# A change to a kernel

A Trainium2 kernel in raw Bass. Each change is traced through the code before it is run; then its result is given, and at the end why.

## The inputs

From the reference program:

~~~python
D_MODEL = 1024
BATCH = 1
SEQ = 256
DEPTH = 2
N_MIXERS = 4
N_PER_MIXER = tuple((DEPTH - m + N_MIXERS - 1) // N_MIXERS for m in range(N_MIXERS))
PLE_DIM = 256
ROPE_THETA = 10000.0
EPS = 1e-6
Q_BLOCK = 128
D_FF = (-((-8 * D_MODEL) // 3) + 255) // 256 * 256
GLA_HEADS = 4
GLA_DK = D_MODEL // 2
GLA_DV = D_MODEL
GLA_HK = GLA_DK // GLA_HEADS
GLA_HV = GLA_DV // GLA_HEADS
GLA_RANK = 16
GLA_TAU = 16.0
GLA_CHUNK = 64
GLA_IN = 2 * GLA_DK + 2 * GLA_DV + 2 * GLA_RANK
DIFF_HEAD_DIM = 64
DIFF_HEADS = D_MODEL // (2 * DIFF_HEAD_DIM)
DIFF_IN = 3 * D_MODEL
SSD_D_INNER = 2 * D_MODEL
SSD_HEAD_DIM = 64
SSD_HEADS = SSD_D_INNER // SSD_HEAD_DIM
SSD_GROUPS = 8
SSD_STATE = 128
SSD_CONV = 5
SSD_CHUNK = 128
SSD_CONV_DIM = SSD_D_INNER + 2 * SSD_GROUPS * SSD_STATE
SSD_IN = SSD_D_INNER + SSD_CONV_DIM + 2 * SSD_HEADS
DIL_PAIRS = ((128, 1), (512, 4), (2048, 16))
DIL_GROUPS = len(DIL_PAIRS)
DIL_HEADS = 16
DIL_HEAD_DIM = 64
DIL_WIDTH = DIL_HEADS * DIL_HEAD_DIM
def setup_inputs(seed=0):
    out = dict(first_inputs(seed))
    for name, value in second_inputs(seed + 1).items():
        if name != "x":
            out[name + "_2"] = value
    return out
def setup_inputs(seed=0):
    import zlib
    import numpy as np
    out = dict(_drawn_inputs(seed))
    spreads = {}
    factors = {'ple_norm': 4.369,
     'gla_b_gate_f': 8.0,
     'gla_b_gate_b': 8.0,
     'diff_lam_q1': 4.683,
     'diff_lam_k1': 6.922,
     'diff_lam_q2': 3.745,
     'diff_lam_k2': 6.36,
     'norm_g_2': 4.069,
     'q_norm_g_2': 8.0,
     'k_norm_g_2': 8.0}
    for name, (base, spread) in spreads.items():
        noise = np.random.default_rng([zlib.crc32(name.encode()), seed]).standard_normal(out[name].shape)
        drawn = base * np.exp(spread * noise) if base else spread * noise
        out[name] = jnp.asarray(drawn.astype(out[name].dtype))
    for name, factor in factors.items():
        out[name] = (out[name] * factor).astype(out[name].dtype)
    return out
~~~

## The kernel

This version passes the check below. Parts that the changes do not touch are left out, as marked.

~~~python
import math
from contextlib import ExitStack
import numpy as np
import concourse.bass as bass
from concourse import mybir
from concourse.alu_op_type import AluOpType as ALU
F32 = mybir.dt.float32
F32R = mybir.dt.float32r
U32 = mybir.dt.uint32
ACT = mybir.ActivationFunctionType
AXX = mybir.AxisListType.X
P = 128
SEQ, D = 256, 1024
TT = SEQ // P
KT = D // P
NW = 512
EPS = 1e-6
FF = (-((-8 * D) // 3) + 255) // 256 * 256
FKT = FF // P
FT = FF // 256
# ... lines 21 to 28 left out
DF_H, DF_HD = 8, 64
LAMBDA_INIT = 0.8 - 0.6 * math.exp(-0.3)
MB_H, MB_HD = 16, 64
CONV_K = 3
IN, OUT = KT // 2, [KT // 4] * 4
# ... lines 34 to 51 left out
for _n in TILES:
    END.append(END[-1] + _n)
UNITS = END[-1]
# ... lines 55 to 61 stand in the diff
PIECES = ("gla0 q0", "gla0 q1", "gla1 q0", "gla1 q1", "mix0 h1", "mix0 q0", "mix0 q1", "ple0 q0", "ple0 q1", "gate0 t0", "gate0 t1", "df q1", "mix1 h1", "mix1 q0", "mix1 q1", "ple1 q0", "ple1 q1", "gate1 t0", "gate1 t1",
          "cv q0", "cv q1", "mb h1", "mb q0", "mb q1")
GATE_ORDER = ((0, 0), (0, 1), (1, 0), (0, 2), (0, 3))
# ... lines 65 to 158 left out
C_NORM, C_GLA, C_DF, C_QG, C_KG, C_CONV, N_COLS = 0, 64, 66, 67, 68, 69, 69 + KT * CONV_K
K_ID, K_TRI, K_MASK, K_COS, K_SIN, K_DIST, N_CONST = 0, 128, 384, 640, 768, 896, 896 + 384
R_GQ, R_GK, R_LAM, N_ROWS = 0, 128, 256, 512
T_BANKS = (4, 5, 6, 7)
# ... lines 163 to 168 left out
class Count:
    def __init__(self, sem):
        self.sem, self.value = sem, {}
    def up(self, name, by=1):
        self.value[name] = self.value.get(name, 0) + by
        return self.value[name]
    def wait(self, eng, name, value):
        if value > 0:
            eng.wait_ge(self.sem(name), value)
def build(nc, stream, x, p, cols_d, rows_d, consts_d, wgate_d, out):
    ctx = ExitStack()
    with ctx:
        def sb(name, shape, dt=F32, scope=ctx):
            return scope.enter_context(nc.sbuf_tensor(name, shape, dt))
        sems = {}
        def sem(name):
            if name not in sems:
                sems[name] = ctx.enter_context(nc.semaphore(name))
            return sems[name]
        bank = [ctx.enter_context(nc.psum_tensor(f"bank{b}", [P, NW], F32)) for b in range(8)]
# ... lines 189 to 194 left out
        X = (sb("x_hi", [P, KT, SEQ], F32R), sb("x_lo", [P, KT, SEQ], F32R))
        Y = (sb("y_hi", [P, KT, SEQ], F32R), sb("y_lo", [P, KT, SEQ], F32R))
        PT = (sb("p_hi", [P, 2, SEQ], F32R), sb("p_lo", [P, 2, SEQ], F32R))
        p_tok = sb("p_tok", [P, 2, TT, PLE])
        cols = sb("cols", [P, N_COLS])
# ... lines 200 to 208 left out
        ident = consts[:, K_ID:K_ID + P]
# ... lines 210 to 221 left out
        warm, zR = gr[:, 0, 0:SEQ], gr[:, 0, SEQ:2 * SEQ]
# ... lines 223 to 225 left out
        wz = sb("gla_wz", [P, KT, 2, 2 * GLA_R], F32R, scope=s)
# ... lines 227 to 253 left out
        dsq65 = sb("df_sq", [P, TT, 8, DF_HD + 1], scope=s)
# ... lines 255 to 270 left out
        dsq = dsq65[:, :, :, :].rearrange("p t a e -> p t (a e)")
# ... lines 272 to 275 left out
        cu = sb("cv_u", [P, 2, SEQ + CONV_K - 1], scope=s)
# ... lines 277 to 282 left out
        msq65 = sb("mb_sq", [P, TT, 8, MB_HD + 1], scope=s)
        mzT = msq65[:, 0, :, :].rearrange("p a e -> p (a e)")[:, 0:NW]
        mT = sb("mb_qkT", [P, 2, KT, SEQ], scope=s)
        mv = sb("mb_v", [P, TT, D], scope=s)
        mz = sb("mb_z", [P, TT, D], scope=s)
        moT = sb("mb_oT", [P, KT, SEQ], scope=s)
# ... lines 289 to 292 left out
        mss = sb("mb_ss", [P, 3, TT * 8], scope=s)
        mstat = sb("mb_stat", [P, 2, 4], scope=s)
        msum = sb("mb_sum", [P, TT, MB_H], scope=s)
        mrec = sb("mb_rec", [P, TT, MB_H], scope=s)
        s.close()
        O_BANK = (4, 7, 4, 7)
        X_BANK = (4, 5)
        S_BANK = ((4, 5), (6, 7))
        GLA_EDGE = (0, 3)
        DF_Y_BANK = (7, 7, 4, 5)
        DF_T_BANK = (7, 6)
        def p_parts(n, k):
# ... lines 305 to 323 left out
        def gla_gain(kt):
            return cols[:, C_GLA + kt % 2:C_GLA + kt % 2 + 1]
# ... lines 326 to 329 left out
        ffn_dram = nc.dram_tensor("ffn_blocks", (2 * FT, P, NW), F32, kind="Internal").ap()
        block = ctx.enter_context(nc.Block())
        def layer(n):
# ... lines 333 to 344 stand in the diff
                sp.dma_start(wg[32 * g:32 * g + GLA_R, :], wgate_d[g // 2 * GLA_R:(g // 2 + 1) * GLA_R, at])\
                    .then_inc(sem("wg_in"), 16)
                sp.dma_start(wg[32 * g + GLA_R:32 * g + GLA_R + 1, :], wgate_d[32:33, at]).then_inc(sem("wg_in"), 16)
# ... lines 348 to 351 left out
            for tile in PAIRED + (DF_IN,):
                for n, (t, k) in enumerate(order_of(tile)):
                    SOURCE[END[tile] + n] = END[tile] + (KT // 2) * t + k
# ... lines 355 to 358 left out
            def fetch(lo, hi):
                for n in range(lo, hi):
# ... lines 361 to 364 left out
                    sp.wait_ge(sem(f"raw{n % PACE}"), 16 * (n // PACE))
                    sp.dma_start(raw[:, n % SLOTS, :], stream[SOURCE[n]]).then_inc(sem(f"raw{n % PACE}"), 16)
            def middle(n, tin):
                for t in range(FT):
# ... lines 369 to 372 left out
                    c.up(f"ffn_out{par}", 16)
# ... lines 374 to 416 left out
            fetch(PACE, 2 * PACE + 1)
            fetch(2 * PACE + 1, SLOTS + 3)
# ... lines 419 to 466 left out
        def _(pool):
            c = Count(sem)
            def step(ins):
                ins.then_inc(sem("pool_step"), 1)
                c.wait(pool, "pool_step", c.up("pool_step"))
            def power(src, mean, dst, n, scale, eps=EPS):
# ... lines 473 to 478 left out
            def df_tables():
                cos = consts[:, K_COS:K_COS + 2 * DF_HD].rearrange("p (t e) -> p t e", t=TT)
                sin = consts[:, K_SIN:K_SIN + 2 * DF_HD].rearrange("p (t e) -> p t e", t=TT)
                half = DF_HD // 2
# ... lines 483 to 485 left out
                gk = rows[:, R_GK:R_GK + 2 * DF_HD]
                step(nc.gpsimd.tensor_scalar(gk, gk, DF_HD ** 0.5, 0.0, ALU.mult, ALU.add))
                for w in range(2):
                    for m in range(2):
                        g = rows[:, (R_GQ, R_GK)[w] + m * DF_HD:(R_GQ, R_GK)[w] + (m + 1) * DF_HD]
                        lo, hi = m * DF_HD, (m + 1) * DF_HD
                        nc.gpsimd.tensor_tensor(rot[:, w, 0, :, lo:hi], cos, g.unsqueeze(1).to_broadcast([P, TT, DF_HD]),
                                                ALU.mult)
                        nc.gpsimd.tensor_tensor(rot[:, w, 1, :, lo:lo + half], sin[:, :, 0:half],
                                                g[:, half:DF_HD].unsqueeze(1).to_broadcast([P, TT, half]), ALU.mult)
                        nc.gpsimd.tensor_tensor(rot[:, w, 1, :, lo + half:hi], sin[:, :, half:DF_HD],
                                                g[:, 0:half].unsqueeze(1).to_broadcast([P, TT, half]), ALU.mult)\
                            .then_inc(sem("df_rot"), 1)
            step(nc.gpsimd.memset(ident, 0.0))
            nc.gpsimd.affine_select(ident, ident, pattern=[[-1, P]], compare_op=ALU.not_equal, fill=1.0, base=0,
                                    channel_multiplier=1).then_inc(sem("ident"), 1)
            nc.gpsimd.memset(neg_half[:, :], -0.5).then_inc(sem("pool_step"), 1)
            c.wait(pool, "pool_step", c.up("pool_step"))
# ... lines 504 to 567 left out
        def _(act):
# ... lines 569 to 571 left out
            def split_to(end):
                for u in range(pos[0], min(end, UNITS)):
                    c.wait(act, f"raw{u % PACE}", 16 * (u // PACE + 1))
# ... lines 575 to 578 left out
            def lhs_hi(dst, gain, banks, kt0=None):
                kt0 = 2 * (banks[0] - T_BANKS[0]) if kt0 is None else kt0
                for n, b in enumerate(banks):
                    c.wait(act, "lhs_filled", c.up("lhs_filled"))
# ... lines 583 to 586 left out
                    last.then_inc(sem("lhs_hi"), 1)
            def norm_gain(j):
                return lambda kt: cols[:, C_NORM + j * KT + kt:C_NORM + j * KT + kt + 1]
# ... lines 590 to 596 left out
            def mixer_lhs(j, dst, out):
                split_to(END[out + 4] - 1 + AHEAD + 1)
                lhs_hi(dst, norm_gain(j), (4,))
                squares(j, 0)
                pair_hi(norm_gain(j), dst, f"mix{(j - 1) // 3} h1", 2)
# ... lines 602 to 604 left out
            def second_hi(j, dst, name, base):
                split_to(base + 8)
                for q in range(2):
                    pair_hi(norm_gain(j), dst, f"{name} q{q}", 4 + 2 * q)
# ... lines 609 to 613 left out
            def square(j, half, t):
# ... lines 615 to 617 left out
                c.up("stats")
            def next_lhs(j, dst, tile):
                first = tile + 1
                split_to(END[first] + 2 + AHEAD)
                lhs_hi(dst, norm_gain(j), (4,))
                squares(j, 0)
                split_to(END[first + 1] + 1 + AHEAD)
                pair_hi(norm_gain(j), dst, "mb h1", 2)
                squares(j, 1)
                second_hi(j, dst, "mb", END[first + 1])
            def evacuate(tile, j, dst, width, signal, func=ACT.Copy, scale=None):
                act.wait_ge(sem("rstd"), j + 1)
                c.wait(act, "w_used", done_at(tile))
# ... lines 631 to 636 stand in the diff
            def head_squares(tile, j, sq, n, sig_ss, signal):
                for k in range(TT):
                    if n:
                        act.wait_ge(sem(sig_ss), TT * (n - 1) + k + 1)
                    A(sq[:, k, :, 0:DF_HD], bank[2 * (tile % 2) + k][:, :].rearrange("p (a e) -> p a e", a=8), ACT.Square,
# ... lines 642 to 647 left out
            A(wz[:, :, 0, :], raw[:, 0, 0:Z_COLS].rearrange("p (k n) -> p k n", k=KT), ACT.Copy)\
                .then_inc(sem("w_hi"), 1)
            pos[0] = 2
            act.wait_ge(sem("cols_in"), 16)
            c.up("lhs_filled")
            for n in range(1, KT // 2):
                split_to(n + 2 if n < 3 else n + 1)
# ... lines 655 to 660 stand in the diff
            def gla_tile(t):
                half = slice((t - 3) // 2 * NW, ((t - 3) // 2 + 1) * NW)
                if t == 3:
# ... lines 664 to 668 left out
            for u, step, arg in gla_order("act"):
# ... lines 670 to 692 left out
                elif step == "out":
                    act.wait_ge(sem("gla_head"), arg + 1)
                    for t in range(TT):
# ... lines 696 to 698 left out
                        c.up("gla_sq")
                elif step == "yhi":
                    pair_hi(gla_gain, Y, f"gla{arg // 2} q{arg % 2}", 2 * arg)
            def ffn(n, src):
# ... lines 703 to 705 left out
                def tile(t):
                    split_to(done_at(t) + AHEAD)
                    c.wait(act, "w_used", done_at(t))
                    for k in range(TT):
                        A(sg[:, (t - tin) % 2, k, :], bank[2 * (t % 2) + k][:, 0:256], ACT.Silu,
                          scale=rstd[:, j, k:k + 1]).then_inc(sem("ffn_silu"), 1)
                        c.up("ffn_silu")
# ... lines 713 to 727 left out
                for kt in range(4):
                    A(src[0][:, kt, :].rearrange("p (t i b) -> p t i b", t=TT, b=B),
                      hland[:, :, :].rearrange("p i (k t b) -> p k t i b", k=4, t=TT)[:, kt], ACT.Copy,
                      scale=norm_gain(j)(kt)).then_inc(sem("h_hi"), 1)
# ... lines 732 to 734 left out
                pair_hi(norm_gain(j), src, f"ple{n} q0", 4)
                pair_hi(norm_gain(j), src, f"ple{n} q1", 6)
                A(spare[:, n:n + 1], cols[:, 0:1], ACT.Sigmoid)
                act.wait_ge(sem("rstd"), j + 1)
                for half in range(2):
# ... lines 740 to 748 left out
                    if half == 0:
                        split_to(END[t + 2] + 2 + AHEAD)
                        squares(j + 1, 0)
                        for k in range(TT):
                            act.wait_ge(sem(f"g_land{k}"), 16 * turn(f"gate{n} t{k}"))
                            for kt in range(4):
                                last = A((Y if src is X else X)[0][:, kt, k * P:(k + 1) * P].rearrange("p (i b) -> p i b", b=B),
                                         sland[:, k, :, kt * B:(kt + 1) * B], ACT.Copy, scale=norm_gain(j + 1)(kt))
# ... lines 757 to 759 left out
                if n == 0:
                    lhs_hi(Y, norm_gain(j + 1), (6,))
                squares(j + 1, 1)
                if n == 0:
                    split_to(END[DF_IN] + 2 + AHEAD)
                    pair_hi(norm_gain(j + 1), Y, "df q1", 6)
                if n == 1:
                    second_hi(j + 1, X, "cv", END[CV_IN] - 1)
            ffn(0, X)
            def df_tile(t):
# ... lines 770 to 774 left out
                head_squares(DF_IN + t, 3, dsq65, t, "df_ss", "df_sq")
# ... lines 776 to 800 left out
            def df_out(hd):
# ... lines 802 to 812 left out
                A(osq[:, :, 2 * (n % 2):2 * (n % 2) + 2, P], dstat[:, 2 * n:2 * n + 2, 8:10].rearrange("p a q -> p q a"),
                  ACT.Square, scale=by * EPS ** 0.5).then_inc(sem("df_osq"), 1)
# ... lines 815 to 913 left out
        def _(dve):
# ... lines 915 to 917 left out
            def split_to(end):
                for u in range(pos[0], min(end, UNITS)):
                    c.wait(dve, "w_hi", u + 1)
                    V.tensor_tensor(wlo[:, u % SLOTS, :], raw[:, u % SLOTS, :],
                                    whi[:, u % RING, :].bitcast(F32), ALU.subtract).then_inc(sem("w_lo"), 1)
                pos[0] = max(pos[0], min(end, UNITS))
            def lhs_lo(dst, gain, banks, kt0=None):
                kt0 = 2 * (banks[0] - T_BANKS[0]) if kt0 is None else kt0
                for n, b in enumerate(banks):
                    c.wait(dve, "lhs_hi", c.up("lhs_hi"))
                    kt = kt0 + 2 * n
                    if gain is None:
                        V.tensor_tensor(dst[1][:, kt:kt + 2, :], bank[b][:, :].rearrange("p (k s) -> p k s", k=2),
                                        dst[0][:, kt:kt + 2, :].bitcast(F32), ALU.subtract)\
                            .then_inc(sem("lhs"), 1)
                        continue
                    for k in range(2):
                        last = V.scalar_tensor_tensor(dst[1][:, kt + k, :], bank[b][:, k * SEQ:(k + 1) * SEQ],
                                                      gain(kt + k), dst[0][:, kt + k, :].bitcast(F32),
                                                      ALU.mult, ALU.subtract)
                    last.then_inc(sem("lhs"), 1)
            def norm_gain(j):
                return lambda kt: cols[:, C_NORM + j * KT + kt:C_NORM + j * KT + kt + 1]
# ... lines 941 to 957 left out
            def pair_lo(gain, dst, name, kt0):
                n = piece(name)
                for k in range(2):
                    kt = kt0 + k
                    dve.wait_ge(sem("g_hi"), 2 * n + k + 1)
                    for t in range(TT):
                        at = slice(t * P, (t + 1) * P)
                        part = landed(name).rearrange("p i (k t b) -> p k t i b", k=2, t=TT)[:, k, t]
                        last = V.scalar_tensor_tensor(dst[1][:, kt, at].rearrange("p (i b) -> p i b", b=B), part,
                                                      gain(kt),
                                                      dst[0][:, kt, at].bitcast(F32).rearrange("p (i b) -> p i b", b=B),
                                                      ALU.mult, ALU.subtract)
# ... lines 970 to 973 left out
            def second_lo(j, dst, name, base):
                split_to(base + 8)
                for q in range(2):
                    pair_lo(norm_gain(j), dst, f"{name} q{q}", 4 + 2 * q)
                dve.wait_ge(sem("g_lhs"), piece(f"{name} q1") + 1)
            def parts_out(out, j, dst):
# ... lines 980 to 982 left out
                lhs_lo(dst, norm_gain(j), (4,))
# ... lines 984 to 986 left out
                pair_lo(norm_gain(j), dst, name + " h1", 2)
                pair_blk(name + " q1", news, 6, False)
                second_lo(j, dst, f"mix{(j - 1) // 3}", END[out + 4])
            V.memset(warm[:, :], 0.0).then_inc(sem("warm"), 1)
# ... lines 991 to 996 left out
            dve.wait_ge(sem("ident"), 1)
            dve.wait_ge(sem("gla_spread"), 1)
            for part in (0, 32):
                for d in range(2):
                    V.tensor_copy(spread[part:part + 32, d * 64:(d + 1) * 64].rearrange("p (t n) -> p t n", t=TT)[:, :, 0:GLA_R],
                                  ident[part:part + 32, part + d * GLA_R:part + (d + 1) * GLA_R].unsqueeze(1)
                                  .to_broadcast([32, TT, GLA_R])).then_inc(sem("gla_spread"), 1)
# ... lines 1004 to 1011 stand in the diff
                lhs_lo(X, norm_gain(0), (T_BANKS[n],))
                if n == 0:
                    dve.wait_ge(sem("w_hi"), 1)
                    V.tensor_tensor(wlo[:, 1, :], raw[:, 1, :], whi[:, 1, :].bitcast(F32), ALU.subtract)\
                        .then_inc(sem("w_lo"), 1)
                    pos[0] = 2
                    dve.wait_ge(sem("w_hi"), 2)
                    V.tensor_tensor(wz[:, :, 1, :], raw[:, 0, 0:Z_COLS].rearrange("p (k n) -> p k n", k=KT),
                                    wz[:, :, 0, :].bitcast(F32), ALU.subtract).then_inc(sem("w_lo"), 1)
# ... lines 1021 to 1072 left out
            for u, step, arg in gla_order("dve"):
                split_to(u + 1 if step in ("zT", "z4") else u + AHEAD - 2 if step == "tile" else u + AHEAD)
                if step == "zT":
                    dve.wait_ge(sem("rstd"), 1)
                    for t in range(TT):
                        V.tensor_scalar(gtmp[:, t, 0:P], ident, rstd[:, 0, t:t + 1], None, ALU.mult)\
# ... lines 1079 to 1098 left out
                elif step == "gates":
                    for g in range(4):
                        dve.wait_ge(sem("gla_pre"), g + 1)
                        V.tensor_scalar(gtmp[:, g, :].bitcast(U32), bank[T_BANKS[g]][:, :].bitcast(U32), 0x80000000, None,
                                        ALU.bitwise_or).then_inc(sem("gla_abs"), 1)
                elif step == "ln":
                    for g in (2 * arg, 2 * arg + 1):
                        dve.wait_ge(sem("gla_ln"), g + 1)
                        V.scalar_tensor_tensor(la4[:, g, :], bank[T_BANKS[g]][:, :], 0.0, gtmp[:, g, :],
                                               ALU.min, ALU.subtract).then_inc(sem("gla_la"), 1)
# ... lines 1109 to 1128 left out
            parts_out(GLA_OUT, 1, X)
            def ffn(n, src):
                tin, tout, tple = layer(n)
                j = 3 * n + 1
                def product(t):
                    split_to(done_at(t) + AHEAD)
                    for k in range(TT):
                        c.wait(dve, "ffn_silu", c.up("ffn_silu"))
# ... lines 1137 to 1141 left out
                        c.up("ffn_mid")
                    blocks(t)
                def blocks(t):
# ... lines 1145 to 1150 left out
                    c.up(f"ffn_out{par}", 16)
# ... lines 1152 to 1157 left out
                def parts(t, kt, at):
# ... lines 1159 to 1163 left out
                    c.wait(dve, f"ffn_land{par}", c.up(f"ffn_land{par}", 16))
                    V.tensor_scalar(rows_of(0), src_ap, 1.0, None, ALU.mult).then_inc(sem("ffn_hi"), 1)
                    c.wait(dve, "ffn_hi", c.up("ffn_hi"))
                    V.tensor_tensor(rows_of(1), src_ap, rows_of(0).bitcast(F32), ALU.subtract)\
# ... lines 1168 to 1179 left out
                for k in range(2):
                    dve.wait_ge(sem("pT_hi"), 2 * n + k + 1)
                    V.tensor_tensor(PT[1][:, k, :].rearrange("p (t i b) -> p t i b", t=TT, b=B), p_parts(n, k),
                                    PT[0][:, k, :].bitcast(F32).rearrange("p (t i b) -> p t i b", t=TT, b=B),
                                    ALU.subtract).then_inc(sem("pT"), 1)
# ... lines 1185 to 1191 left out
                for kt in range(4):
                    dve.wait_ge(sem("h_hi"), 4 * n + kt + 1)
                    for t in range(TT):
                        at = slice(t * P, (t + 1) * P)
                        last = V.scalar_tensor_tensor(src[1][:, kt, at].rearrange("p (i b) -> p i b", b=B), h_parts(kt, t),
                                                      norm_gain(j)(kt),
                                                      src[0][:, kt, at].bitcast(F32).rearrange("p (i b) -> p i b", b=B),
                                                      ALU.mult, ALU.subtract)
# ... lines 1200 to 1213 left out
                pair_lo(norm_gain(j), src, f"ple{n} q0", 4)
                pair_lo(norm_gain(j), src, f"ple{n} q1", 6)
                for half in range(2):
# ... lines 1217 to 1232 left out
                    dst = Y if src is X else X
                    if half == 0:
                        split_to(END[t + 2] + 2 + AHEAD)
                        for k in range(TT):
                            for kt in range(4):
                                dve.wait_ge(sem("g_hi"), 2 * piece(f"gate{n} t{k}") + kt // 2 + 1)
                                at = slice(k * P, (k + 1) * P)
                                last = V.scalar_tensor_tensor(dst[1][:, kt, at].rearrange("p (i b) -> p i b", b=B),
                                                              sland[:, k, :, kt * B:(kt + 1) * B], norm_gain(j + 1)(kt),
                                                              dst[0][:, kt, at].bitcast(F32).rearrange("p (i b) -> p i b", b=B),
                                                              ALU.mult, ALU.subtract)
                                if k == 1 and kt % 2 == 1:
                                    last.then_inc(sem("g_lhs"), 1)
                    elif n == 0:
                        pair_blk("df q1", 12 * n + 10, 6, True)
                        split_to(END[DF_IN] + AHEAD)
                        lhs_lo(dst, norm_gain(j + 1), (6,))
                        split_to(END[DF_IN] + 2 + AHEAD)
                        pair_lo(norm_gain(j + 1), dst, "df q1", 6)
                    else:
                        second_blk("cv", 12 * n + 10)
                        second_lo(j + 1, dst, "cv", END[CV_IN] - 1)
# ... lines 1255 to 1261 stand in the diff
            dve.wait_ge(sem("df_lam"), 1)
            V.tensor_reduce(lam[:, 0:2], do[:, 0, 0:2 * DF_HD].rearrange("p (a e) -> p a e", a=2), AXX, ALU.add)\
# ... lines 1264 to 1296 left out
            def df_lambda():
                dve.wait_ge(sem("df_lamexp"), 1)
                V.tensor_tensor(lam[:, 4:5], lam[:, 3:4], lam[:, 2:3], ALU.subtract).then_inc(sem("df_lam"), 1)
                dve.wait_ge(sem("df_lam"), 3)
                V.tensor_scalar(lam[:, 5:6], lam[:, 4:5], LAMBDA_INIT, None, ALU.subtract).then_inc(sem("df_lam"), 1)
# ... lines 1302 to 1329 left out
            def df_y(n):
                dve.wait_ge(sem("df_orstd"), n + 1)
                dve.wait_ge(sem("df_o"), n + 1)
                o4 = do[:, :, n * SEQ:(n + 1) * SEQ].rearrange("p q (a e) -> p q a e", a=2)
                f4 = dss[:, 2, 4 * n:4 * n + 4].rearrange("p (q a) -> p q a", q=TT)
# ... lines 1335 to 1341 stand in the diff
                    head_sums(arg, dsq65, dss, "df_sq", "df_ss", "df_rstd")
                elif step in ("rope", "more"):
                    df_rope(arg, step == "more")
# ... lines 1345 to 1355 left out
                elif step == "norm":
                    df_y(arg)
                elif step == "pair":
# ... lines 1359 to 1365 stand in the diff
                    c.wait(dve, "cv_act", c.up("cv_act"))
                    for m in range(2):
                        src = bank[2 * (t % 2) + k][:, (1 - m) * P:(2 - m) * P]
# ... lines 1369 to 1371 left out
                    c.up("cv_prod")
            def conv_blocks(t):
# ... lines 1374 to 1378 left out
                c.up(f"cv_out{par}", 16)
            def conv_parts(t, blk, at, last=False):
                par = (t - CV_IN) % 2
                split_to(at + AHEAD)
                if last:
                    dve.wait_ge(sem("cv_T_filled"), 1)
                    part = [bank[T_BANKS[par]][:, m * SEQ:(m + 1) * SEQ].rearrange("p (t i b) -> p t i b", t=TT, b=B)
                            for m in range(2)]
                else:
                    c.wait(dve, f"cv_land{par}", c.up(f"cv_land{par}", 16))
                    part = [cland[:, par, :, :].rearrange("p i (m t b) -> p m t i b", m=2, t=TT)[:, m] for m in range(2)]
                def tap(k):
                    return cols[:, bass.ds(blk * CONV_K + (C_CONV + k), 1)]
                def step(ins):
                    ins.then_inc(sem("cv_step"), 1)
                    c.wait(dve, "cv_step", c.up("cv_step"))
                step(V.tensor_copy(cu[:, par, CONV_K - 1:].rearrange("p (t i b) -> p t i b", t=TT, b=B), part[0]))
                step(V.tensor_scalar(cc[:, 0, :], cu[:, par, 0:SEQ], tap(0), None, ALU.mult))
                step(V.scalar_tensor_tensor(cc[:, 1, :], cu[:, par, 1:SEQ + 1], tap(1), cc[:, 0, :],
                                            ALU.mult, ALU.add))
                step(V.scalar_tensor_tensor(cc[:, 2, :], cu[:, par, 2:SEQ + 2], tap(2), cc[:, 1, :],
                                            ALU.mult, ALU.add))
                step(V.tensor_tensor(*(cc[:, n, :].rearrange("p (t i b) -> p t i b", t=TT, b=B) for n in (3, 2)), part[1],
                                     ALU.mult))
# ... lines 1403 to 1409 stand in the diff
                conv_product(t)
                conv_blocks(t)
                conv_parts(t - 1, t - 1 - CV_IN, END[t + 1] + (3 if t == CV_IN + 1 else 1))
# ... lines 1413 to 1421 left out
            split_to(END[CV_OUT] + 6 + AHEAD)
            lhs_lo(X, norm_gain(7), (4,))
            residual(CV_OUT + 1, 1)
# ... lines 1425 to 1434 stand in the diff
                if hd >= 2:
                    dve.wait_ge(sem("mb_exp"), TT * (hd - 1))
# ... lines 1437 to 1453 left out
            def mb_zn(g):
# ... lines 1455 to 1459 left out
                V.tensor_tensor(z4, z4, mrec[:, :, 4 * g:4 * g + 4].unsqueeze(3).to_broadcast([P, TT, 4, MB_HD]),
# ... lines 1461 to 1473 left out
            def mb_ylo(g):
                for k in (2 * g, 2 * g + 1):
                    dve.wait_ge(sem("mb_yhi"), k + 1)
                    V.tensor_tensor(Y[1][:, k, :], moT[:, k, :], Y[0][:, k, :].bitcast(F32), ALU.subtract)\
                        .then_inc(sem("mb_lhs"), 1)
            for u, step, arg in mb_order("dve"):
                split_to(u + AHEAD)
                if step == "sums":
                    head_sums(arg, msq65, mss, "mb_sq", "mb_ss", "mb_rstd")
# ... lines 1483 to 1503 left out
                dve.wait_ge(sem("last"), n + 1)
# ... lines 1505 to 1507 left out
        def _(pe):
            c = Count(sem)
            T = nc.tensor
            free = {}
            def place(w, u):
                return u % (RING if w is whi else SLOTS)
            def claim(b):
                if b in free:
                    c.wait(pe, *free[b])
            UPPER = {"lhs": ("lhs_hi", 1), "mb_lhs": ("mb_yhi", 1), "cv_lhs": ("cv_step", 6), "ffn_lhs": ("ffn_hi", 1)}
            def product(tile, lhs, signal, kt0=0, need=None, hooks=(), beside=None, part=None,
# ... lines 1519 to 1522 left out
                for k in range(n) if only is None else (only,):
# ... lines 1524 to 1531 left out
                    fresh = None if need is None else need[kt0 // 2 + k]
# ... lines 1533 to 1535 left out
                        pe.wait_ge(sem("x_first"), 1)
# ... lines 1537 to 1544 left out
                    if turned:
                        turned_unit(u, pair, k, kt0 + 2 * k, lhs, upper, fresh, n, inside)
                        continue
                    if u == UNITS - 1:
                        last_unit(u, pair, k, kt0 + 2 * k, lhs, n)
# ... lines 1550 to 1552 left out
                    for turn, (t, kk, i) in enumerate(order):
# ... lines 1554 to 1559 left out
                        last = T.matmul(bank[pair + t][:, :],
                                        lhs[a][:, kt, t * P:(t + 1) * P],
# ... lines 1562 to 1565 left out
                if signal is not None:
                    for t in range(TT):
                        free[pair + t] = (signal, c.up(signal))
            def last_unit(u, pair, k, kt, lhs, n):
                c.wait(pe, "w_lo", u + 1)
                for m, (t, lo, hi) in enumerate(LAST):
# ... lines 1572 to 1574 left out
                    for kk in range(2):
                        for i, a, w in ((0, 0, whi), (1, 0, wlo), (2, 1, whi)):
                            last = T.matmul(bank[b][:, 0:hi - lo], lhs[a][:, kt + kk, t * P:(t + 1) * P],
                                            w[:, place(w, u), kk * NW + lo:kk * NW + hi],
                                            start=t == 1 and kk == i == 0, stop=kk == 1 and i == 2)
                    last.then_inc(sem("last"), 1)
            def turned_unit(u, pair, k, kt, lhs, upper, fresh, n, inside):
                for i, a, w in ((0, 0, whi), (2, 1, whi), (1, 0, wlo)):
# ... lines 1583 to 1588 left out
                    for kk in range(2):
# ... lines 1590 to 1592 left out
                        for hd in range(GLA_H):
                            last = T.matmul(bank[pair + hd // 2][:, hd % 2 * SEQ:(hd % 2 + 1) * SEQ],
                                            w[:, place(w, u), kk * NW + hd * P:kk * NW + (hd + 1) * P], lhs[a][:, kt + kk, :],
# ... lines 1596 to 1598 left out
            def lhs_T(src, banks, kt0=None):
                need = []
                kt0 = 2 * (banks[0] - T_BANKS[0]) if kt0 is None else kt0
                for n, b in enumerate(banks):
                    claim(b)
                    for k in range(2):
                        for t in range(TT):
                            kt = kt0 + 2 * n + k
                            last = T.transpose(bank[b][:, k * SEQ + t * P:k * SEQ + (t + 1) * P],
                                               src[:, t, kt * P:(kt + 1) * P], ident)
                    last.then_inc(sem("lhs_filled"), 1)
                    free[b] = ("lhs", c.up("lhs"))
                    need.append(free[b])
                return need
# ... lines 1613 to 1616 left out
            def first_tiles(tile, lhs, signal, need, beside=None):
                for n, (t, k) in enumerate(order_of(tile)):
                    product(tile + t, lhs, signal if k == 3 else None, need=need if t == 0 else None,
# ... lines 1620 to 1623 left out
            def parts(tile, lhs, need, beside, version=None):
                got = []
                for n, (t, k) in enumerate(((0, 0), (1, 0), (0, 1), (1, 1))):
                    product(tile + t, lhs, None, part=0, need=need if t == 0 else None, beside=beside,
                            only=k, at=END[tile] + n)
                for t in range(2):
                    hooks = [(1, lambda: got.extend(h_T(0, version)))] if version and t == 1 else ()
                    product(tile + 2 + t, lhs, "h_new", kt0=4, part=1, need=need if t == 0 else None, beside=beside,
                            hooks=hooks)
                return got
            def chained(tile, lhs, signal, version, need=None, hooks=()):
                got = []
                product(tile, lhs, signal, need=need, hooks=hooks)
                product(tile + 1, lhs, signal, hooks=[(2, lambda: got.extend(h_T(0, version)))])
                return got
            pe.wait_ge(sem("warm"), 1)
            for n in range(WARM):
                last = T.matmul(bank[1][:, 0:SEQ], warm[:, 0:P], warm[:, :], start=True, stop=True)
            last.then_inc(sem("w_used"), 1)
            pe.wait_ge(sem("ident"), 1)
# ... lines 1644 to 1652 stand in the diff
                pe.wait_ge(sem("w_lo"), 2)
                pe.wait_ge(sem("lhs"), KT // 2)
                for kt in range(KT):
                    for a in range(2):
                        last = T.matmul(bank[6][0:4 * GLA_R, 0:SEQ], wz[:, kt, :, :].rearrange("p i n -> p (i n)"),
                                        X[a][:, kt, :], start=kt == a == 0, stop=kt == KT - 1 and a == 1)
                last.then_inc(sem("gla_z_filled"), 1)
                free[6] = ("gla_zT", 1)
            def z_factors():
                pe.wait_ge(sem("gla_diag"), 3)
                claim(4)
                for t in range(TT):
                    last = T.matmul(bank[4][:, t * P:(t + 1) * P], gtmp[:, 2, 0:P],
                                    gtmp[:, t, 0:P], start=True, stop=True)
                last.then_inc(sem("gla_factors"), 1)
                free[4] = ("gla_zT", 1)
            def z_spread():
# ... lines 1670 to 1673 left out
                T.matmul(bank[5][:, 0:SEQ], spread[:, :], zT[:, :], start=True, stop=True)\
                    .then_inc(sem("gla_z4_filled"), 1)
                free[5] = ("gla_z4", 1)
            def pre_gates():
                pe.wait_ge(sem("gla_z4"), 1)
                pe.wait_ge(sem("wg_in"), 8 * 16)
                for g in range(4):
                    claim(T_BANKS[g])
                for k in range(2):
                    for g in range(4):
                        r, hd = slice(32 * g, 32 * g + GLA_R + 1), 2 * (g % 2) + k
                        last = T.matmul(bank[T_BANKS[g]][:, k * SEQ:(k + 1) * SEQ], wg[r, hd * P:(hd + 1) * P], zR[r, :],
                                        start=True, stop=True)
                        if k == 1:
                            last.then_inc(sem("gla_pre"), 1)
                            free[T_BANKS[g]] = ("gla_la", g + 1)
            def gla_cross(d):
# ... lines 1691 to 1694 left out
                for hd in range(GLA_H):
                    last = T.matmul(bank[b][:, hd * P:(hd + 1) * P], kD[:, d, hd * SEQ + GLA_C:hd * SEQ + 3 * GLA_C],
                                    qEE[:, d, hd * P:(hd + 1) * P], start=True, stop=True)
                last.then_inc(sem("gla_cross_filled"), 1)
                free[b] = ("gla_cross", d + 1)
            def gla_scores(t):
                pe.wait_ge(sem("gla_gated"), 6)
                for d in range(2):
                    claim(S_BANK[t][d])
                    for hd in range(GLA_H):
                        for half in range(2):
                            at = slice(hd * SEQ + t * P + half * GLA_C, hd * SEQ + t * P + (half + 1) * GLA_C)
                            to = hd * P + half * GLA_C
                            T.matmul(bank[S_BANK[t][d]][half * GLA_C:(half + 1) * GLA_C, to:to + GLA_C],
                                     kE[:, d, at], qE[:, d, at], start=True, stop=True, skip_group_check=True)
                pe.wait_ge(sem("gla_kD"), 6)
                for hd in range(GLA_H):
                    for d in range(2):
# ... lines 1713 to 1715 left out
                        last = T.matmul(bank[S_BANK[t][d]][key:key + GLA_C, hd * P + query:hd * P + query + GLA_C],
                                        kD[:, d, k0:k0 + GLA_C], qE[:, d, q0:q0 + GLA_C],
                                        start=True, stop=True, skip_group_check=True)
                        if hd == GLA_H - 1:
                            last.then_inc(sem("gla_scores"), 1)
                            free[S_BANK[t][d]] = ("gla_probs", TT * t + d + 1)
            def gla_o(hd):
# ... lines 1723 to 1727 left out
                for t in range(TT):
                    at = slice(t * GLA_HV, (t + 1) * GLA_HV)
                    T.matmul(bank[b][:, at], probs[:, t, hd * P:(hd + 1) * P],
# ... lines 1731 to 1733 left out
                    last = T.matmul(bank[b][:, at], cross[:, 1 - t, hd * P:(hd + 1) * P],
                                    gv[:, 1 - t, hd * GLA_HV:(hd + 1) * GLA_HV], start=False, stop=True)
                last.then_inc(sem("gla_head"), 1)
                free[b] = ("gla_y", 2 * hd + 2)
# ... lines 1738 to 1756 left out
            product(GLA_IN + 1, X, "gla_in", need=need, beside=gla_beside, turned=True,
                    inside=lambda u: x_T(u) if u < KT // 2 else None)
            product(GLA_IN + 2, X, "gla_in", beside=gla_beside, turned=True)
            for t in range(3, 7):
                product(GLA_IN + t, X, "gla_in", beside=gla_beside)
            got = parts(GLA_OUT, Y, gla_halves, gla_beside, 1)
            def ffn(n, src, got):
                tin, tout, tple = layer(n)
                other = Y if src is X else X
# ... lines 1766 to 1770 left out
                need = [("ffn_lhs", FT * n + k + 1) for k in range(FT)]
                product(tout, M, "h_new", need=need)
# ... lines 1773 to 1775 left out
                for at, (t, k) in enumerate(GATE_ORDER):
                    product(tple + t, PT if t else src, "ple_gated" if t else "ple_sig" if k == 3 else None,
                            need=[("pT", 2 * (n + 1))] if t else more2, only=k, at=END[tple] + at)
# ... lines 1779 to 1783 left out
                c.up("h_new", 4)
                return half1
            half = ffn(0, X, got)
# ... lines 1787 to 1978 left out
def _constants():
    i = np.arange(P)
    same = (i[:, None] // GLA_C) == (i[None, :] // GLA_C)
    up = same & (i[:, None] <= i[None, :])
# ... lines 1983 to 1994 left out
def kernel(**inputs):
# ... lines 1996 to 2013 left out
    cols = np.concatenate(
# ... lines 2015 to 2032 left out
~~~

## The check

Each version is built for the chip and then run in the instruction-level simulator with its race detector on. The run must end, and the outputs must be finite and agree with the reference within bounds. A version can fail by a data race, a semaphore race, a deadlock, NaN or inf, wrong values, a read of memory that it has not written, or a refusal by the build. The simulator fills memory that was never written with NaN and refuses most reads of bytes that still belong to an earlier tile.

## Change 1, to the kernel above

~~~diff
--- before.py
+++ after.py
@@ -55,7 +55,7 @@
 Z_COLS = 2 * GLA_R * KT
 PACE, SLOTS, RING = 4, 12, 8
 Z_AT = 4
-WARM, KEEP = 4, 2
+WARM = 3
 AHEAD = 6
 PAIRED = (FFN_IN0, FFN_IN1, CV_IN, MB_IN)
 LAST = ((0, 0, NW), (1, 0, NW // 2), (1, NW // 2, NW))
@@ -333,12 +333,13 @@
             return (FFN_IN0, FFN_OUT0, PLE0) if n == 0 else (FFN_IN1, FFN_OUT1, PLE1)
         @block.sync
         def _(sp):
-            for n in range(KT // 2):
+            sp.dma_start(h[:, 0, 0:P], x[0:P, 0:P]).then_inc(sem("x_block"), 16)
+            sp.dma_start(cols[:, :], cols_d).then_inc(sem("cols_in"), 16)
+            sp.dma_start(h[:, :, P:2 * P], x[:, P:2 * P].rearrange("(t p) d -> p t d", p=P)).then_inc(sem("x_in0"), 16)
+            for n in range(1, KT // 2):
                 at = slice(2 * n * P, 2 * (n + 1) * P)
                 sp.dma_start(h[:, :, at], x[:, at].rearrange("(t p) d -> p t d", p=P)).then_inc(sem(f"x_in{n}"), 16)
-                if n == 0:
-                    sp.dma_start(cols[:, :], cols_d).then_inc(sem("cols_in"), 16)
-                elif n < PACE - 1:
+                if n < PACE - 1:
                     sp.dma_start(raw[:, n + 1, :], stream[n + 1]).then_inc(sem(f"raw{n + 1}"), 16)
             for g in range(4):
                 at = slice(g // 2 * GLA_K, (g // 2 + 1) * GLA_K)
@@ -631,6 +632,7 @@
                 for t in range(TT):
                     A(dst(t), bank[2 * (tile % 2) + t][:, 0:width], func,
                       scale=(scale if scale is not None else rstd[:, j, :])[:, t:t + 1]).then_inc(sem(signal), 1)
+            nc.scalar.dma_start(h[:, 1, 0:P], x[P:2 * P, 0:P]).then_inc(sem("x_block"), 16)
             nc.scalar.dma_start(raw[:, 1, 0:NW], stream[1][:, 0:NW]).then_inc(sem("raw_first"), 16)
             nc.scalar.dma_start(raw[:, 1, NW:], stream[1][:, NW:]).then_inc(sem("raw1"), 16)
             nc.scalar.dma_start(raw[:, 0, 0:Z_COLS], stream[0][:, 0:Z_COLS]).then_inc(sem("raw0"), 16)
@@ -655,6 +657,8 @@
                 lhs_hi(X, norm_gain(0), (T_BANKS[n],))
                 split_to(n + 2)
                 if n < 3:
+                    if n == 1:
+                        act.wait_ge(sem("x_block"), 2 * 16)
                     for k in (2 * n - 2, 2 * n - 1):
                         act.wait_ge(sem(f"x_in{k}"), 16)
                     squares(0, n - 1)
@@ -1004,8 +1008,8 @@
             V.memset(spread[4 * GLA_R:4 * GLA_R + 1, :].rearrange("p (g n) -> p g n", g=4)[:, :, GLA_R:GLA_R + 1], 1.0)\
                 .then_inc(sem("gla_spread"), 1)
             dve.wait_ge(sem("cols_in"), 16)
-            dve.wait_ge(sem("lhs_filled"), 1)
             for k in range(2):
+                dve.wait_ge(sem(("x_turned", "lhs_filled")[k]), 1)
                 V.tensor_scalar(X[0][:, k, :], bank[T_BANKS[0]][:, k * SEQ:(k + 1) * SEQ], norm_gain(0)(k), None,
                                 ALU.mult).then_inc(sem(("x_first", "lhs_hi")[k]), 1)
             for n in range(KT // 2):
@@ -1255,7 +1259,7 @@
             ffn(0, X)
             dve.wait_ge(sem("rows_in"), 16)
             HD2 = DF_HD // 2
-            V.memset(dsq65[:, :, :, DF_HD:DF_HD + 1], DF_HD * EPS).then_inc(sem("df_eps"), 1)
+            V.memset(dsq65[:, :, :, DF_HD:DF_HD + 1], DF_HD * EPS).then_inc(sem("dve_const"), 1)
             lrow = rows[:, R_LAM:R_LAM + 4 * DF_HD].rearrange("p (a b e) -> p a b e", a=2, b=2)
             V.tensor_tensor(do[:, 0, 0:2 * DF_HD].rearrange("p (a e) -> p a e", a=2),
                             lrow[:, :, 0, :], lrow[:, :, 1, :], ALU.mult).then_inc(sem("df_lam"), 1)
@@ -1335,7 +1339,7 @@
                 V.tensor_tensor(o4, o4, f4.unsqueeze(3).to_broadcast([P, TT, 2, P]), ALU.mult)\
                     .then_inc(sem("df_y"), 1)
             dve.wait_ge(sem("df_rot"), 4)
-            dve.wait_ge(sem("df_eps"), 1)
+            dve.wait_ge(sem("dve_const"), 1)
             for u, step, arg in df_order("dve"):
                 split_to(u + AHEAD)
                 if step == "sums":
@@ -1359,7 +1363,7 @@
                     lhs_lo(X, lambda kt: cols[:, C_DF:C_DF + 1], (DF_Y_BANK[arg],), 2 * arg)
             parts_out(DF_OUT, 4, Y)
             ffn(1, Y)
-            V.memset(cu[:, :, 0:CONV_K - 1], 0.0).then_inc(sem("cv_pad"), 1)
+            V.memset(cu[:, :, 0:CONV_K - 1], 0.0).then_inc(sem("dve_const"), 1)
             def conv_product(t):
                 split_to(done_at(t) + (3 if t == CV_IN else AHEAD))
                 for k in range(TT):
@@ -1403,7 +1407,7 @@
                 step(V.tensor_scalar(Y[0][:, bass.ds(blk, 1), :], cc[:, 3, :].unsqueeze(1), 1.0, None, ALU.mult))
                 V.tensor_tensor(Y[1][:, bass.ds(blk, 1), :], cc[:, 3, :].unsqueeze(1),
                                 Y[0][:, bass.ds(blk, 1), :].bitcast(F32), ALU.subtract).then_inc(sem("cv_lhs"), 1)
-            dve.wait_ge(sem("cv_pad"), 1)
+            dve.wait_ge(sem("dve_const"), 2)
             conv_product(CV_IN)
             conv_blocks(CV_IN)
             for t in range(CV_IN + 1, CV_IN + 3):
@@ -1425,10 +1429,10 @@
             second_blk("mb", 26)
             pair_lo(norm_gain(7), X, "mb h1", 2)
             second_lo(7, X, "mb", END[MB_IN])
-            V.memset(msq65[:, :, :, MB_HD:MB_HD + 1], MB_HD * EPS).then_inc(sem("mb_eps"), 1)
+            V.memset(msq65[:, :, :, MB_HD:MB_HD + 1], MB_HD * EPS).then_inc(sem("dve_const"), 1)
             V.tensor_copy(mgain[:, 0:1], cols[:, C_QG:C_QG + 1])
             V.tensor_scalar(mgain[:, 1:2], cols[:, C_KG:C_KG + 1], MB_HD ** 0.5, None, ALU.mult).then_inc(sem("mb_gain"), 1)
-            dve.wait_ge(sem("mb_eps"), 1)
+            dve.wait_ge(sem("dve_const"), 3)
             def mb_max(hd):
                 slope = 2.0 ** (-8.0 * (hd + 1) / MB_H)
                 dve.wait_ge(sem("mb_scores"), hd + 1)
@@ -1644,9 +1648,17 @@
             def x_T(n):
                 pe.wait_ge(sem(f"x_in{n}"), 16)
                 return lhs_T(h, (T_BANKS[n],))
-            need = x_T(0)
-            for n in range(KEEP):
-                T.matmul(bank[1][:, 0:SEQ], warm[:, 0:P], warm[:, :], start=True, stop=True)
+            for k in range(2):
+                if k == 0:
+                    pe.wait_ge(sem("x_block"), 2 * 16)
+                else:
+                    T.matmul(bank[1][:, 0:P], warm[:, 0:P], warm[:, 0:P], start=True, stop=True)
+                    pe.wait_ge(sem("x_in0"), 16)
+                for t in range(TT):
+                    last = T.transpose(bank[4][:, k * SEQ + t * P:k * SEQ + (t + 1) * P], h[:, t, k * P:(k + 1) * P], ident)
+                last.then_inc(sem(("x_turned", "lhs_filled")[k]), 1)
+            free[4] = ("lhs", c.up("lhs"))
+            need = [free[4]]
             need += [("lhs", n + 1) for n in range(1, KT // 2)]
             def z_product():
                 claim(6)
~~~

### Trace

1. The hunks, in order.
- Constants: `WARM, KEEP = 4, 2` becomes `WARM = 3`.
- Sync queue: the first x block is split. `h[:, 0, 0:P]` goes to `x_block`, then `cols`, then `h[:, :, P:2 * P]` to `x_in0`. The loop now starts at n=1.
- ScalarE prologue: a new DMA fills `h[:, 1, 0:P]`, with `x_block` +16.
- ScalarE, n==1: an added wait on `x_block` for 32 before `squares`.
- VectorE: the single `lhs_filled` wait becomes one wait per k, `x_turned` and then `lhs_filled`. It reads bank 4.
- VectorE: `df_eps`, `cv_pad` and `mb_eps` merge into `dve_const`, waited for at 1, 2 and 3.
- TensorE: `x_T(0)` and the KEEP matmuls are replaced by a two-trip loop on banks 4 and 1, which raises `x_turned` and `lhs_filled`.

2. Constants. The printed use of `KEEP` is removed with the loop `for n in range(KEEP)`. The warm loop still binds `last` for n=0,1,2 and raises `w_used` once after it, so no later `w_used` count moves. That closes on those lines.

3. Do the split DMAs still fill every byte of `h`? Columns 0:128 for t=0 come from `x[0:P, 0:P]` on the sync queue, and for t=1 from `x[P:2 * P, 0:P]` on the ScalarE queue. Columns 128:256 for both t come from the `x_in0` DMA. Trips n=1,2,3 fill 256:512, 512:768 and 768:1024. The four ranges cover 1024 columns with no overlap. Each small DMA is a [128, 128] fp32 copy with 512-byte rows and matching shapes on both sides.

4. Raw units: the old `elif n < PACE - 1` fetched n=1 and n=2, into raw[2] and raw[3]. The new `if n < PACE - 1` in a loop from 1 fetches the same two. `cols_in` still gets 16 once. Nothing is dropped.

5. Could one `x_block` wait be met by the wrong increments? Two DMAs from two queues each add 16, and both waiters ask for `2 * 16`, which is the whole printed total. The Trainium skill's DMA page says intermediate values tell nothing about which bytes have landed, while the full count does. At 32 both copies have landed, so no partial sum meets the wait.

6. Readers of `h` columns 0:256. TensorE trip k=0 reads `h[:, t, 0:P]` for t=0,1 after `x_block` 32; trip k=1 reads `h[:, t, P:2P]` after `x_in0` 16. ScalarE at n=1 waits for `x_block` 32 and then `x_in0` and `x_in1` before `squares(0, 0)`. The new wait replaces the cover that `x_in0` no longer gives to columns 0:128. Those reads are ordered.

7. `dve_const`. VectorE raises it at the `dsq65` memset (1), the `cu` memset (2) and the `msq65` memset (3). The wait for 1 stands before `df_order`, and the `cu` memset comes later in the same stream, after `ffn(1, Y)`. The wait for 2 stands before `conv_product(CV_IN)`, and the third memset comes after the conv part. When each wait runs, only the needed increments have been issued, so 1, 2 and 3 each have a single meaning.

8. TensorE counters. `x_T(0)` went through `lhs_T`: `claim(4)` with `free` not yet holding 4, four transposes, `lhs_filled` +1, `free[4] = ("lhs", c.up("lhs"))`, and a one-element `need`. The new loop also gives `lhs_filled` one increment at k=1, one `c.up("lhs")`, and `need = [free[4]]`. The later `("lhs", n + 1)` for n=1..3 keeps its numbers. `ident` was waited for before this point.

9. Deadlock? VectorE at k=0 waits for `x_turned` 1, raised by the last k=0 transpose. That needs only `x_block` and `ident`. At k=1 it waits for `lhs_filled` 1, which needs `x_in0`. TensorE does not wait for VectorE inside the loop. No cycle appears.

10. The extra matmul writes `bank[1][:, 0:P]` from `warm`, whose memset was waited for. The earlier writers of bank 1 are the warm matmuls on the same engine, and the skill's TensorE page says matmuls start and complete in program order. No printed reader touches bank 1 at this point.

11. Bank 4 within the two trips. k=0, t=0,1 writes columns 0:128 and 128:256. k=1 writes 256:384 and 384:512. In fp32 that is bytes 0 to 1023 and 1024 to 2047 of one 2 KiB bank, on all 128 partitions. Both halves are the same physical bank.

12. Can VectorE read bank 4 while TensorE writes it? `x_turned` is raised by the second transpose of k=0. VectorE then passes `dve.wait_ge(sem(("x_turned", "lhs_filled")[k]), 1)` with k=0 and runs `V.tensor_scalar(X[0][:, 0, :], bank[T_BANKS[0]][:, 0:SEQ], ...)`. `T_BANKS[0]` is 4.

13. TensorE, after raising `x_turned`, issues the small matmul into bank 1, waits for `x_in0` 16 and transposes into `bank[4][:, 256:512]`. `x_in0` comes from a DMA alone. VectorE's read raises `x_first`, and no line in this loop waits on `x_first`; the printed wait for it is inside `product`, later on TensorE. So nothing orders the k=0 read before the k=1 writes, or after them.

14. Do the disjoint columns save it? The skill's PSUM page says that a TensorE write and a VectorE read in the same bank and 32-partition quadrant at the same time raise a collision even at disjoint columns, and that hardware neither arbitrates nor stalls. Both accesses span all four quadrants. Before the change the one `lhs_filled` wait put all four transposes ahead of both VectorE reads, and that cover is gone for k=0.

15. Could DMA timing keep them apart? `cols_in`, `x_block` and `x_in0` are issued close together from two queues, and completion is not ordered by issue. If `x_in0` has landed when k=0 ends, the k=1 transposes follow after one 128-column matmul, about when VectorE wakes. The overlap is reachable, and no semaphore excludes it.

16. Weighing. Data coverage, `x_block`, `dve_const` and the `lhs` counts all hold. The remaining fault is the unordered VectorE read of bank 4 beside TensorE's writes to its other half. Bytes do not overlap, so values could come out right in simulation, but the race detector is expected to report a PSUM bank conflict early in the run. The residual doubt is whether the detector judges by bank or by bytes.

Verdict before the run: it fails with a data race (chance of passing: 22 in 100).

### Result

The version failed with a data race.

~~~text
PsumBankConflict: PSUM bank conflict (core 0): PE WRITE(bank4) and the earlier DVE READ(bank4) both use PSUM bank 4, partitions 0-31, and nothing orders them: the earlier instruction is DVE instruction #12 and engine PE is only synchronized with DVE instructions through #1.
Prior Instruction I-3037 : DVE TensorScalarPtr wait:S[x_turned]>=1 out=[dt.float32r@x_hi_set:[[2048, 128], [1, 256]]] in=[dt.float32@bank4_set:[[512, 128], [1, 256]], dt.float32@cols_set:[[93, 128], [1, 1]]] op0=AluOpType.mult reverse0=False op1=AluOpType.bypass reverse1=False apply_transpose=False is_tensor_scalar_addr=False is_scalar_tensor_tensor=False is_tensor_tensor_scan=False negate_second_output=False  update:S[x_first]++1
Current Instruction I-5073 :  PE Matmult wait:S[x_in0]>=16 out=[dt.float32@bank4_set+256:[[512, 128], [1, 128]]] in=[dt.float32@consts_set:[[1280, 128], [1, 128]], dt.float32@h_set+128:[[2048, 128], [1, 128]]] start_tensor_calc=True stop_tensor_calc=True is_transpose=True tile_size=(128, 128) tile_position=(0, 0) 
~~~

## Trying a fix

Steps 12 to 14 found this fault. The prior instruction is the VectorE `tensor_scalar` that waits for `x_turned` and raises `x_first`; the current one is the TensorE transpose into `bank4_set+256`, which waits only for `x_in0`. TensorE knows VectorE through #1, and the read is #12.

~~~diff
--- before.py
+++ after.py
@@ -1655,4 +1655,5 @@
                     T.matmul(bank[1][:, 0:P], warm[:, 0:P], warm[:, 0:P], start=True, stop=True)
                     pe.wait_ge(sem("x_in0"), 16)
+                    pe.wait_ge(sem("x_first"), 1)
                 for t in range(TT):
                     last = T.transpose(bank[4][:, k * SEQ + t * P:k * SEQ + (t + 1) * P], h[:, t, k * P:(k + 1) * P], ident)
~~~

The k=0 VectorE read raises `x_first`, so the new wait puts both k=1 transposes after it. The k=1 read still waits for `lhs_filled`, and later writes to bank 4 follow `lhs`. The failed run executed the k=0 read before these transposes, so no cycle is expected. No count changes. The remaining risk is a second fault in left-out lines, such as a waiter for a renamed semaphore or a reader of `h`. Chance of passing: 88 in 100.

The patched version passed the check.

The pass confirms that the `x_first` wait orders the k=0 read before both k=1 transposes; the patched version was not run on a chip. The patch cures the fault and keeps the early k=0 read. It gives up the overlap of that read with those transposes. Turning the two halves into separate banks would be another place to mend. The merge into `dve_const` and the split DMAs ran only together with the rest.

## Why change 1 failed

The rule that decides the case is the PSUM page's: a TensorE write and a VectorE read conflict by bank and 32-partition quadrant, not by columns. Before the change, the single `lhs_filled` wait put all four transposes ahead of both VectorE reads.

A chip is exposed too when the accesses coincide: the PSUM page measures an error and mostly wrong read data even at disjoint columns. A late `x_in0` would hide it; not run.

The trace in hindsight. The forecast before the first run was right, by the right cause. Step 13 decided it, with step 14 supplying the bank rule.

Step 3 is false at "The four ranges cover 1024 columns": it lists five column ranges (0:128, 128:256, 256:512, 512:768, 768:1024) filled by six DMAs, the first range taking two. Coverage still holds.

Step 9 is false at "That needs only `x_block` and `ident`": TensorE also passes `pe.wait_ge(sem("warm"), 1)` first. VectorE's earlier `V.memset(warm[:, :], 0.0)` raises it, so no cycle follows.

The result settles step 16's doubt: the detector judges by bank and partitions, since the columns are disjoint. Step 6 rests partly on `squares`, whose lines are left out. The check found no second fault in the patched version.

To carry over. When one semaphore for a filled PSUM bank is split so that a reader starts after half of it, check whether the remaining TensorE writes go to the same bank and quadrants and whether any wait orders them with that read; disjoint columns do not separate them.
